# A change to a kernel

A Trainium2 kernel in raw Bass. Each change is traced through the code before it is run; then its result is given, and at the end why.

## The inputs

From the reference program:

~~~python
D_MODEL = 1024
BATCH = 1
SEQ = 256
DEPTH = 2
GRID_W = 64
CTX_LEN = 256
EPS = 1e-6
N_MOD = 6
SSD_HEADS = 16
SSD_HEAD_DIM = 64
SSD_INNER = SSD_HEADS * SSD_HEAD_DIM
SSD_GROUPS = 4
SSD_STATE = 128
SSD_CONV = 5
SSD_CHUNK = 128
SSD_BC = SSD_GROUPS * SSD_STATE
SSD_CONV_DIM = SSD_INNER + 2 * SSD_BC
SSD_STATE_COLS = SSD_CONV_DIM + 2 * SSD_HEADS
CF_CH = 1024
CF_KERNEL = 31
AB_IN = SSD_INNER + SSD_STATE_COLS + 2 * CF_CH
AB_OUT = SSD_INNER + CF_CH
HG_HEADS = 8
HG_DK = 128
HG_DV = D_MODEL // HG_HEADS
HG_KEY = HG_HEADS * HG_DK
HG_VAL = HG_HEADS * HG_DV
HG_CHUNK = 64
HG_IN = HG_KEY + 2 * HG_VAL + 2 * HG_KEY
N_EXPERTS = 16
N_EXPERT_GROUPS = 4
EXPERTS_PER_GROUP = N_EXPERTS // N_EXPERT_GROUPS
TOP_K = 2
D_EXPERT = 512
N_EVEN = (DEPTH + 1) // 2
N_ODD = DEPTH // 2
ROPE_THETA = 10000.0
NORM_EPS = 1e-6
NEG_INF = -1e30
TINY = 1e-30
D_FF = 2816
Q_BLOCK = 128
MLA_HEADS = 8
MLA_NOPE = 64
MLA_ROPE = 32
MLA_V = 64
MLA_Q_LORA = 256
MLA_KV_LORA = 128
GLA_HEADS = 4
def setup_inputs(seed=0):
    out = dict(first_inputs(seed))
    for name, value in second_inputs(seed + 1).items():
        if name != "x":
            out[name + "_2"] = value
    return out
def setup_inputs(seed=0):
    import zlib
    import numpy as np
    out = dict(_drawn_inputs(seed))
    spreads = {}
    factors = {'hg_lb': 4.181,
     'ffn_norm_2': 3.403,
     'mix_norm_2': 3.073,
     'mla_q_norm_2': 8.0,
     'mla_kv_norm_2': 8.0,
     'gla_b_a_2': 3.239,
     'gla_out_norm_2': 7.05,
     'nsa_pos_k_2': 8.0,
     'final_norm_2': 8.039,
     'nsa_pos_v_2': 8.0}
    for name, (base, spread) in spreads.items():
        noise = np.random.default_rng([zlib.crc32(name.encode()), seed]).standard_normal(out[name].shape)
        drawn = base * np.exp(spread * noise) if base else spread * noise
        out[name] = jnp.asarray(drawn.astype(out[name].dtype))
    for name, factor in factors.items():
        out[name] = (out[name] * factor).astype(out[name].dtype)
    return out
~~~

## The kernel

This version passes the check below. Parts that the changes do not touch are left out, as marked.

~~~python
from contextlib import ExitStack, contextmanager
import numpy as np
import concourse.bass as bass
from concourse import mybir
F32 = mybir.dt.float32
F32R = mybir.dt.float32r
U32 = mybir.dt.uint32
ALU = mybir.AluOpType
ACT = mybir.ActivationFunctionType
AX = mybir.AxisListType
P = 128
D = 1024
KD = D // P
SEQ = 256
TT = 2 * SEQ
NT = TT // P
# ... lines 17 to 26 left out
    VCOL[_name] = _n
    _n += _w
NV = _n
# ... lines 30 to 36 stand in the diff
    RCOL[_name] = _n
    _n += _w
NROUTE = _n
# ... lines 40 to 48 left out
class Ring:
    def __init__(self, nc, ctx):
        self.buf, self.landed, self.queue, self.sent, self.used, self.free_at = {}, {}, {}, {}, {}, {}
        for a, n in (("A", 4096), ("B", 4096), ("C", 2048), ("D", 2048)):
            self.buf[a] = ctx.enter_context(nc.sbuf_tensor(f"weights_{a}", [P, n], F32))
# ... lines 54 to 57 left out
    def load(self, sp, area, after, sem=None):
# ... lines 59 to 68 left out
def stage(nc, names):
    handles = {name: nc.alloc_semaphore(name=f"{name}_{nc.next_id()}") for name in names.split()}
    with nc.Block() as block:
        yield block, handles
    nc.clear_and_free_semaphores(list(handles.values()))
    nc.all_engine_barrier()
def chain(eng, sem, base=0):
    n = [0]
    def link(ins):
        n[0] += 1
        ins.then_inc(sem, 1)
        eng.wait_ge(sem, base + n[0])
        return n[0]
    return link
class Program:
    def __init__(self, nc, ctx, d, out):
        self.nc, self.ctx, self.d, self.out = nc, ctx, d, out
        sb = self.sb
        self.ring = Ring(nc, ctx)
        self.open_residual()
        self.H = sb(ctx, "normed", [P, KD, TT])
# ... lines 90 to 93 left out
        self.ps = ctx.enter_context(nc.psum_tensor("ps", [P, 8, 512], F32))
# ... lines 95 to 99 left out
    def sb(self, ctx, name, shape, dt=F32, side=None):
        return ctx.enter_context(self.nc.sbuf_tensor(f"{name}_{self.nc.next_id()}", shape, dt, side=side))
    def open_residual(self):
        self.residual = ExitStack()
        self.X = self.sb(self.residual, "residual", [P, KD, TT], F32, "right")
# ... lines 105 to 108 left out
    def c(self, name, n=P, p=P, off=0):
        c = CCOL[name] + off
        return self.cst[0:p, c:c + n]
# ... lines 112 to 153 left out
        nc, ring, ps, mod, d, cond = self.nc, self.ring, self.ps, self.mod, self.d, self.cond
# ... lines 155 to 228 left out
    def credit(self, engine, sem, column=1):
# ... lines 230 to 235 left out
    def rms_norm(self, src, dst, chunks, tokens, scale, shift=None, permuted=False, eps=None):
        nc, ps = self.nc, self.ps
        halves = [(c, slice(c * SEQ, (c + 1) * SEQ)) for c in range(tokens // SEQ)]
        with ExitStack() as ctx:
# ... lines 240 to 242 left out
            with stage(nc, "squared summed rooted inverted scaled shifted") as (block, s):
                @block.scalar
                def _(act):
# ... lines 246 to 250 left out
                    nc.scalar.activation(root[:], ps[:, 0, 0:tokens], ACT.Sqrt, bias=self.eps[:, 0:1],
                                         scale=1.0 / (chunks * P)).then_inc(s["rooted"], 1)
                    if shift is not None:
                        for k in range(chunks):
                            act.wait_ge(s["scaled"], (k + 1) * len(halves))
                            for c, t in halves:
                                nc.scalar.activation(dst(k, t), dst(k, t), ACT.Identity,
                                                     bias=shift(k, c)).then_inc(s["shifted"], 1)
                @block.tensor
                def _(pe):
                    for k in range(chunks):
                        pe.wait_ge(s["squared"], k + 1)
                        nc.tensor.matmul(ps[:, 0, 0:tokens], self.c("ones"), sq[:, k % 2, :],
                                         start=(k == 0), stop=(k == chunks - 1)).then_inc(s["summed"], 1)
# ... lines 265 to 293 left out
    def out_projection(self, panels, kchunks, rhs, layer, tokens, permuted=False, scale=None):
        nc, ring, ps, X = self.nc, self.ring, self.ps, self.X
        per = 4096 // kchunks // P
        SLOTS, AHEAD, PK = 4, 3, 8
        parts = kchunks // PK
        pieces = KD * parts
# ... lines 300 to 329 left out
                def _(sp):
                    for i, area in enumerate(panels):
                        ring.load(sp, area, per * parts * (i + 1), s["lo_done"])
# ... lines 333 to 385 left out
    def even_in(self, Z, XBC, U, dt_tok, LA):
        nc, ring, ps, H = self.nc, self.ring, self.ps, self.H
# ... lines 388 to 390 left out
        GATED, STATE = 16, 32
# ... lines 392 to 489 left out
                def _(sp):
                    sp.dma_start(wdt[:].rearrange("p k n -> p (k n)"), self.d["w_dt"]).then_inc(s["wdt_in"], 16)
                    sp.dma_start(drow[:], self.d["ssd_rows"].partition_broadcast(P)).then_inc(s["rows_in"], 16)
                    for i, area in enumerate(areas):
                        for h in range(4):
                            ring.load(sp, "CD"[h % 2], 4 * i + h + 1, s["m_used"])
                        ring.load(sp, area, 8 * (i + 1), s["lo_done"])
# ... lines 497 to 553 left out
                def _(pool):
                    nc.gpsimd.memset(U[:], 0.0).then_inc(s["u_zeroed"], 1)
                    nc.gpsimd.memset(XBC[:], 0.0).then_inc(s["x_zeroed"], 1)
# ... lines 557 to 649 left out
        nc, ps, H = self.nc, self.ps, self.H
# ... lines 651 to 656 left out
                def _(sp):
                    sp.dma_start(self.X[:].rearrange("p k t -> p (k t)"), self.d["x"]).then_inc(s["x_in"], 16)
                    sp.wait_ge(s["x_in"], 16)
# ... lines 660 to 696 left out
        nc, ps = self.nc, self.ps
# ... lines 698 to 700 left out
        orders = [[2, 3, 0, 1], [3, 2, 1, 0]]
        steps = [(d, t) for d in range(2) for t in orders[d]]
# ... lines 703 to 715 left out
                            last = nc.tensor.transpose(ps[:, i % 4, t * P:(t + 1) * P], xbc(i, t), self.c("ident"))
# ... lines 717 to 911 left out
                def _(dve):
                    for k in range(KD):
                        nc.vector.tensor_tensor(Z[:, k, :], Z[:, k, :], Y[:, k, :], ALU.mult).then_inc(s["gated"], 1)
# ... lines 915 to 930 left out
        nc, H = self.nc, self.H
        with stage(nc, "hi_done lo_done") as (block, s):
            @block.scalar
            def _(act):
                for k in range(KD):
                    nc.scalar.activation(hi[:, k, :], H[:, k, 0:tokens], ACT.Copy).then_inc(s["hi_done"], 1)
            @block.vector
            def _(dve):
                for k in range(KD):
                    dve.wait_ge(s["hi_done"], k + 1)
                    nc.vector.tensor_tensor(lo[:, k, :], H[:, k, 0:tokens], hi[:, k, :].bitcast(F32), ALU.subtract).then_inc(s["lo_done"], 1)
# ... lines 942 to 947 left out
        nc, ring, ps, X, H, d = self.nc, self.ring, self.ps, self.X, self.H, self.d
# ... lines 949 to 956 left out
        order, at = [], {}
# ... lines 958 to 1014 left out
            hid = self.sb(ctx, "hidden", [P, 512])
# ... lines 1016 to 1143 left out
                            last = nc.tensor.transpose(ps[:, HB, c * P:(c + 1) * P], hid[:, c * P:(c + 1) * P], self.c("ident"))
# ... lines 1145 to 1390 left out
        nc, ring, ps, X, H, d = self.nc, self.ring, self.ps, self.X, self.H, self.d
# ... lines 1392 to 1408 left out
        order, at = [], {}
# ... lines 1410 to 1461 left out
            hid = self.sb(ctx, "hidden", [P, 512])
# ... lines 1463 to 1601 left out
                            last = nc.tensor.transpose(ps[:, HB, c * P:(c + 1) * P], hid[:, c * P:(c + 1) * P], self.c("ident"))
# ... lines 1603 to 1804 left out
        nc, ring, ps, H = self.nc, self.ring, self.ps, self.H
# ... lines 1806 to 1821 left out
                def _(sp):
                    sp.dma_start(rows[:].rearrange("p l n -> p (l n)"), self.d["lb_rows"].partition_broadcast(P)).then_inc(s["rows_in"], 16)
                    for i, area in enumerate(areas):
                        ring.load(sp, area, KD * (i + 1), s["lo_done"])
# ... lines 1826 to 1926 left out
            def _(act):
                for t in range(NT):
                    nc.scalar.activation(LF[:, t, :], K[:, t, :], ACT.Ln).then_inc(s["ln_done"], 1)
            @block.vector
            def _(dve):
                for t in range(NT):
                    dve.wait_ge(s["ln_done"], t + 1)
                    nc.vector.tensor_scalar(K[:, t, :], K[:, t, :], -1.0, 1.0, ALU.mult, ALU.add).then_inc(s["k_done"], 1)
    def recurrence(self, units, lf, kt, kall, q, v, v2, mids, out, context):
        nc, ps, H = self.nc, self.ps, self.H
# ... lines 1937 to 1978 left out
                            last = nc.tensor.transpose(ps[:, KT, t * P:(t + 1) * P], kt(u, t), self.c("ident"))
# ... lines 1980 to 2113 left out
        nc, ps = self.nc, self.ps
# ... lines 2115 to 2127 left out
                def _(pe):
                    for j in range(pairs):
                        pe.wait_ge(s["squared"], j + 1)
                        nc.tensor.matmul(ps[:, j, :], self.c("ones"), sq[:, j, :, :].rearrange("p h t -> p (h t)"),
                                         start=True, stop=True).then_inc(s["summed"], 1)
# ... lines 2133 to 2164 left out
        nc, ps, X, R = self.nc, self.ps, self.X, self.R
# ... lines 2166 to 2172 left out
                def _(sp):
                    sp.dma_start(grow[:], self.d["final_rows"][0].partition_broadcast(P)).then_inc(s["gain_in"], 16)
# ... lines 2175 to 2194 left out
                    nc.vector.tensor_tensor(rstd[:], ssq[:, :, 0], ssq[:, :, 1], ALU.add).then_inc(s["summed"], 1)
# ... lines 2196 to 2205 left out
        nc, ps, R, H = self.nc, self.ps, self.R, self.H
# ... lines 2207 to 2237 left out
                        nc.vector.tensor_scalar(diag[:, t, :], self.c("ident"), rstd[:, t:t + 1], None, ALU.mult).then_inc(s["diag_made"], 1)
# ... lines 2239 to 2241 left out
    def row_projection(self, panels, rhs):
        nc, ring, ps, R = self.nc, self.ring, self.ps, self.R
        SLOTS, LEAD = 6, 5
# ... lines 2245 to 2254 left out
                def _(sp):
                    for i, area in enumerate(panels):
                        ring.load(sp, area, 4 * (i + 1), s["lo_done"])
# ... lines 2258 to 2304 left out
    def feed_forward(self, n):
        nc, ring, ps, R = self.nc, self.ring, self.ps, self.R
        BLOCKS, SLOTS, LEAD = 11, 6, 5
        used = {a: ring.used[a] for a in "ABCD"}
        order, at = [], {}
# ... lines 2310 to 2323 left out
        with ExitStack() as ctx:
# ... lines 2325 to 2329 left out
            hid = self.sb(ctx, "hidden", [P, 2, 256])
# ... lines 2331 to 2336 left out
            with stage(nc, "x_turned xh_done xl_done squared rooted inverted hi_done lo_done used silu_done hid_done hid_turned "
                           "hh_done hl_done added") as (block, s):
                @block.sync
                def _(sp):
                    for m, (kind, b, j) in enumerate(order):
                        if j == (3 if kind == "GU" else 1):
                            ring.load(sp, area_of(kind, b), m + 1, s["lo_done"])
# ... lines 2344 to 2347 left out
                            last = nc.tensor.transpose(ps[:, k, t * P:(t + 1) * P], R[:, t, k * P:(k + 1) * P], self.c("ident"))
# ... lines 2349 to 2432 left out
                def _(dve):
                    V = nc.vector
                    def lo(m):
# ... lines 2436 to 2443 left out
                    def hidden(b):
# ... lines 2445 to 2489 left out
                def _(sp):
                    sp.dma_start(pos[:], self.d["positions"].partition_broadcast(P)).then_inc(s["pos_in"], 16)
# ... lines 2492 to 2509 left out
                def _(act):
                    act.wait_ge(s["link"], 2 + 7 + 8)
                    nc.scalar.activation(sin, sin, ACT.Sin).then_inc(s["sines"], 1)
                    nc.scalar.activation(cos, cos, ACT.Sin).then_inc(s["sines"], 1)
    def rotate(self, jobs, cos, sin, swap):
        nc, ps = self.nc, self.ps
        with ExitStack() as ctx:
            part = self.sb(ctx, "rotated", [P, 2, 2, SEQ])
            with stage(nc, "swapped sin_done cos_done done") as (block, s):
                def wide(t, n):
                    return t.unsqueeze(1).to_broadcast([P, n, SEQ])
# ... lines 2521 to 2530 left out
                def _(dve):
                    for i, x in enumerate(jobs):
# ... lines 2533 to 2536 left out
                        nc.vector.tensor_tensor(part[:, i % 2, 0:n, :], ps[:, i % 2, 0:n * SEQ].rearrange("p (n t) -> p n t", n=n),
                                                wide(sin, n), ALU.mult).then_inc(s["sin_done"], 1)
# ... lines 2539 to 2541 left out
                @block.gpsimd
                def _(pool):
                    for i, x in enumerate(jobs):
# ... lines 2545 to 2703 stand in the diff
    def hybrid_mixer(self):
        nc, ring, ps, H = self.nc, self.ring, self.ps, self.H
        base = ring.chunks
        GAC = 3
        with ExitStack() as ctx:
# ... lines 2709 to 2711 left out
            GK = self.sb(ctx, "gla_k", [P, 2, SEQ])
# ... lines 2713 to 2724 left out
                def _(sp):
                    for dst, name in ((uq[:].rearrange("p k n -> p (k n)"), "w_uq"), (uk[:], "w_uk"), (uv[:], "w_uv"), (a2[:], "w_a2")):
                        sp.dma_start(dst, self.d[name]).then_inc(s["loaded"], 16)
                    sp.dma_start(ba[:], self.d["gla_ba"].partition_broadcast(P)).then_inc(s["loaded"], 16)
                    for i, area in enumerate(areas):
                        ring.load(sp, area, base + (4 * (i + 1) if i < 3 else 14))
# ... lines 2731 to 2781 left out
                            V.tensor_scalar(GQ[:, 2 * m + half, :], ps[:, m, 0:SEQ], self.c("half", 1, off=half), 0.125,
                                            ALU.mult, ALU.mult).then_inc(s["dve_read"], 1)
# ... lines 2784 to 2800 left out
            with ExitStack() as gla:
                spec = dict(units=[(h, 0) for h in range(4)], lf=lambda u, t: LA[:, t, (u // 2) * P:(u // 2 + 1) * P],
                            kt=lambda u, t: GK[:, t, (u // 2) * P:(u // 2 + 1) * P],
# ... lines 2804 to 2812 left out
            Q = self.sb(ctx, "mla_q", [P, 8, SEQ])
            K = self.sb(ctx, "mla_k", [P, 8, SEQ])
            V_ = self.sb(ctx, "mla_v", [P, 2, 512])
# ... lines 2816 to 2818 left out
            with stage(nc, "products act_read dve_read kr_done") as (block, s):
# ... lines 2820 to 2836 left out
                def _(act):
                    for h in range(8):
                        act.wait_ge(s["products"], 2 * h + 1)
                        nc.scalar.activation(Q[:, h, :], ps[:, 2 * (h % 2), 0:SEQ], ACT.Copy).then_inc(s["act_read"], 1)
                @block.vector
                def _(dve):
                    nc.vector.tensor_scalar(KR[:, 0, :], C[:, GAC, :], self.c("rot_rows", 1), None, ALU.mult).then_inc(s["kr_done"], 1)
                    for h in range(8):
                        dve.wait_ge(s["products"], 2 * h + 2)
                        nc.vector.tensor_copy(K[:, h, :], ps[:, 2 * (h % 2) + 1, 0:SEQ]).then_inc(s["dve_read"], 1)
                    for t in range(2):
                        dve.wait_ge(s["products"], 17 + t)
                        nc.vector.tensor_copy(V_[:, t, :], ps[:, 4 + t, :]).then_inc(s["dve_read"], 1)
            self.rope_tables(cos[:], sin[:], 0)
            self.rotate([Q[:, 2 * j:2 * j + 2, :] for j in range(4)] + [KR[:]], cos[:], sin[:], self.c("swap_mla"))
            with stage(nc, "added") as (block, s):
# ... lines 2853 to 2861 stand in the diff
        base = ring.chunks
# ... lines 2863 to 2869 stand in the diff
            VC = self.sb(ctx, "value_cmp", [P, 4, 64])
            GT = self.sb(ctx, "branch_gates", [P, 2, 48])
            cos = self.sb(ctx, "cos", [P, SEQ])
# ... lines 2873 to 2879 stand in the diff
                CM = self.sb(inner, "cmp_masked", [P, 2, 4, SEQ])
                with stage(nc, "w_in act_read dve_read g_sum g_done") as (block, s):
                    def dve_count(j):
# ... lines 2883 to 2917 left out
                    def _(act):
                        for n in range(8):
                            act.wait_ge(ring.chunk_done, base + n + 1)
                            nc.scalar.activation(QR[:, n, :], ps[:, n % 6, 0:SEQ], ACT.Copy).then_inc(s["act_read"], 1)
                        act.wait_ge(s["g_sum"], 1)
                        nc.scalar.activation(GT[:].rearrange("p t n -> p (t n)"), ps[:, 6, 0:96], ACT.Sigmoid).then_inc(s["g_done"], 1)
                    @block.vector
                    def _(dve):
                        for n in range(8, 16):
# ... lines 2927 to 2930 left out
                            else:
                                kv, pair = divmod(n - 12, 2)
                                for half in range(2):
                                    nc.vector.tensor_scalar(CM[:, kv, 2 * pair + half, :], ps[:, n % 6, 0:SEQ],
                                                            self.c("half", 1, off=half), None, ALU.mult).then_inc(s["dve_read"], 1)
# ... lines 2936 to 2939 left out
                self.rotate([QR[:, 2 * j:2 * j + 2, :] for j in range(4)] + [K[:, 2 * j:2 * j + 2, :] for j in range(2)],
                            cos[:], sin[:], self.c("swap_nsa"))
                FL = self.sb(inner, "windows", [P, 2, 4, NC, 32])
# ... lines 2943 to 2949 stand in the diff
                        nc.vector.memset(VC[:], 0.0).then_inc(s["vc_zero"], 1)
                        for kv in range(2):
                            pe_ = self.v(("pos_k", "pos_v")[kv], 0, 32)
# ... lines 2953 to 2957 left out
                                    nc.vector.scalar_tensor_tensor(out=o, in0=pos, scalar=self.c("half", 1, off=g % 2),
                                                                   in1=x[:, part_:part_ + NC, :], op0=ALU.mult,
                                                                   op1=ALU.add).then_inc(s["windows"], 1)
                        dve.wait_ge(s["k_sum"], 1)
                        nc.vector.tensor_copy(kraw[:], ps[:, 2, 0:4 * NC]).then_inc(s["k_copied"], 1)
# ... lines 2963 to 2971 left out
                        nc.vector.tensor_copy(VC[0:NC, :, :], ps[0:NC, 3, 0:256].rearrange("p (g n) -> p g n", g=4)).then_inc(s["k_copied"], 1)
                    @block.tensor
                    def _(pe):
# ... lines 2975 to 2981 left out
                        nc.tensor.matmul(ps[:, 2, 0:4 * NC], W2[:, 0, :], hid[:, 0, :], start=True, stop=True).then_inc(s["k_sum"], 1)
                        pe.wait_ge(s["silu_done"], 2)
# ... lines 2984 to 2986 left out
                        last.then_inc(s["v_sum"], 1)
                        pe.wait_ge(s["k_copied"], 1)
                        nc.tensor.matmul(ps[:, 4, 0:4 * NC], self.c("swap_nsa"), kraw[:], start=True, stop=True).then_inc(s["swapped"], 1)
                    @block.scalar
                    def _(act):
# ... lines 2992 to 3008 stand in the diff
        with ExitStack() as ctx:
            grow = self.sb(ctx, "final_gain_row", [P, D])
            sq = self.sb(ctx, "squares", [P, 2, D])
# ... lines 3012 to 3014 left out
            with stage(nc, "gain_in squared rooted inverted normed stored") as (block, s):
                @block.sync
                def _(sp):
                    sp.dma_start(grow[:], self.d["final_rows"][1].partition_broadcast(P)).then_inc(s["gain_in"], 16)
                    for t in range(2):
                        sp.wait_ge(s["normed"], t + 1)
                        sp.dma_start(self.out[t * P:(t + 1) * P, :], out[:, t, :]).then_inc(s["stored"], 16)
                    sp.wait_ge(s["stored"], 32)
                @block.scalar
                def _(act):
                    for t in range(2):
                        nc.scalar.activation(sq[:, t, :], R[:, t, :], ACT.Square, accum_out=ssq[:, t:t + 1]).then_inc(s["squared"], 1)
                    for t in range(2):
                        act.wait_ge(s["squared"], t + 1)
                        nc.scalar.activation(rstd[:, t:t + 1], ssq[:, t:t + 1], ACT.Sqrt, bias=self.eps[:, 0:1],
                                             scale=1.0 / D).then_inc(s["rooted"], 1)
# ... lines 3031 to 3042 left out
            def _(sp):
                sp.dma_start(self.out, self.X[:].rearrange("p k t -> p (k t)")).then_inc(s["stored"], 16)
                sp.wait_ge(s["stored"], 16)
def pack_panels(w, cols):
    k, n = w.shape
    return np.ascontiguousarray(w.reshape(k // P, P, n // cols, cols).transpose(2, 1, 0, 3)).reshape(n // cols, P, -1)
# ... lines 3049 to 3051 left out
def constants():
    c = np.zeros((P, NCONST), np.float32)
    i = np.arange(P)
    def put(name, a):
        c[:a.shape[0], CCOL[name]:CCOL[name] + a.shape[1]] = a
# ... lines 3057 to 3068 left out
    put("tie", np.tile((j[None, :] < j[:, None]).reshape(1, 16), (P, 1)))
    put("pair_sum", np.tile(np.eye(32)[:, 0:16], (4, 1)))
# ... lines 3071 to 3079 left out
    for name, starts, half in (("swap_mla", (64,), 16), ("swap_nsa", (0, 64), 32)):
        s = np.zeros((P, P), np.float32)
        for at in starts:
            for m in range(half):
                s[at + m + half, at + m] = -1.0
                s[at + m, at + m + half] = 1.0
        put(name, s)
    tri = np.where(i[None, :] <= i[:, None], 0.0, -1e30)
    put("causal_add", np.concatenate([np.zeros((P, P)), tri], 1))
    n = np.arange(16)
# ... lines 3090 to 3095 stand in the diff
    i, e = np.arange(P), np.arange(16)
    for name, a in (("route_row", i), ("route_base", P * e), ("route_over", P * (15 - e)), ("half_base", 64 * e), ("half_over", 64 * (15 - e)),
                    ("route_before", (e[None, :] < e[:, None]).reshape(-1)), ("tile_first", P * np.arange(24))):
        c[:, RCOL[name]:RCOL[name] + len(a)] = a
    c[:, RCOL["token_id"]:RCOL["token_id"] + 4] = i[:, None] + P * np.arange(4)[None, :]
    return c
def arrays_of(x):
# ... lines 3103 to 3164 left out
    w2 = [np.asarray(x[n])[0] for n in ("nsa_ck_w2_2", "nsa_cv_w2_2")]
    a["cmp_w2"] = np.concatenate([np.concatenate([w, w], 1) for w in w2], 1)
    w = np.asarray(x["nsa_w_in_2"])[0]
    wq = w[:, :1024].reshape(D, 2, 2, 4, 64).transpose(0, 1, 3, 2, 4).reshape(D, 1024)
# ... lines 3169 to 3175 stand in the diff
        p = Program(nc, ctx, d, out)
        p.plan()
        everything(p, stages)
# ... lines 3179 to 3226 left out
~~~

## The check

Each version is built for the chip and then run in the instruction-level simulator with its race detector on. The run must end, and the outputs must be finite and agree with the reference within bounds. A version can fail by a data race, a semaphore race, a deadlock, NaN or inf, wrong values, a read of memory that it has not written, or a refusal by the build. The simulator fills memory that was never written with NaN and refuses most reads of bytes that still belong to an earlier tile. The race detector takes semaphore waits and drains, with what follows from them, as order. Queue order serves between TensorE's matmuls and transposes, except in the row-tile case below; on another engine it does not order a compute instruction's write after an earlier compute instruction's read, whatever the distance. It also counts as data races, when nothing orders them, two engines on one PSUM bank and 32-partition quadrant, reads included; two matmuls from different row tiles of one tiling mode into one bank and quadrant; and two Pool instructions in which different Q7 cores both read or both write the same 16 partitions, the cores being counted from each operand's start partition. A wait on an engine's compute instruction covers its earlier compute instructions. Most reads of SBUF or PSUM bytes last written under another tensor's name are refused, padding included.

## Change 1, to the kernel above

~~~diff
--- before.py
+++ after.py
@@ -30,7 +30,8 @@
 ROWS = [("router_b", 64), ("dt_bias", 32), ("a_log", 32), ("pos", SEQ)]
 CONSTS = [("ident", P), ("ones", P), ("upper", P), ("lower", P), ("up64", P), ("lo64", P),
           ("xup64", P), ("xlo64", P), ("upper_x", P), ("lower_x", P), ("tie", 16), ("half", 2), ("ropef", 2), ("pair_sum", 16),
-          ("swap_mla", P), ("swap_nsa", P), ("rot_rows", 1), ("causal_add", 2 * P), ("cmp_mask", 32), ("cmp_add", 32)]
+          ("swap_mla", P), ("swap_nsa", P), ("rot_rows", 1), ("causal_add", 2 * P), ("cmp_mask", 32), ("cmp_add", 32),
+          ("cmp_spread", P), ("cmp_block", 8)]
 ROUTING = [("route_row", P), ("route_base", 16), ("route_over", 16), ("half_base", 16), ("half_over", 16), ("route_before", 256), ("tile_first", 24), ("token_id", 4)]
 RCOL, _n = {}, 0
 for _name, _w in ROUTING:
@@ -2545,159 +2546,216 @@
                         n = x.shape[1]
                         pool.wait_ge(s["swapped"], i + 1)
                         nc.gpsimd.tensor_tensor(x, x, wide(cos, n), ALU.mult).then_inc(s["cos_done"], 1)
-    def attention(self, heads, q, keys, values, scale, out, compressed=None, weights=None):
+    def attention(self, n, nb, queries, keys, values, scale, out, compressed=None, gates=None):
         nc, ps = self.nc, self.ps
-        nb = keys(0).shape[1]
         NC = 15
-        comp0 = nb * SEQ
-        width = comp0 + (P if compressed else 0)
-        na = nb + (1 if compressed else 0)
-        units = [(h, t) for h in range(heads) for t in range(2)]
+        units = [(c, t) for c in range(n) for t in range(2)]
         N = len(units)
         with ExitStack() as ctx:
-            PR = self.sb(ctx, "probs", [P, 2, width])
-            PT = self.sb(ctx, "probs_t", [P, 2, width])
-            negmax = self.sb(ctx, "neg_max", [P, 2, 4])
-            total = self.sb(ctx, "total", [P, 2, 4])
-            with stage(nc, "scores_done masked maxed exp_done link scaled transposed pt_copied summed o_copied") as (block, s):
-                def wide(t):
-                    return (t + 1) * P
+            PR = self.sb(ctx, "probs", [P, 2, 2, nb, SEQ])
+            PT = self.sb(ctx, "probs_t", [P, 2, 4 * nb * P])
+            DG = self.sb(ctx, "diagonals", [P, 2, 2 * nb, P])
+            negmax = self.sb(ctx, "neg_max", [P, 2, 2 * nb])
+            total = self.sb(ctx, "total", [P, 2, 2 * nb])
+            if compressed:
+                CP = self.sb(ctx, "cmp_probs", [P, 2, 16, 16])
+                CT = self.sb(ctx, "cmp_probs_t", [P, 4, P])
+                VB = self.sb(ctx, "cmp_value_blocks", [P, 16, 64])
+                ctot = self.sb(ctx, "cmp_total", [P, 2, 16])
+            with stage(nc, "scores_done masked maxed exp_done link scaled transposed pt_copied summed o_copied "
+                           "c_scores c_ready c_exp c_scaled c_turned ct_copied v_spread v_blocks") as (block, s):
                 def pieces(u):
-                    h, t = units[u]
-                    all_ = [(b * SEQ + kt * P, values(h, b, kt)) for b in range(nb) for kt in range(t + 1)]
-                    if compressed:
-                        all_.append((comp0, compressed[1](h)))
-                    return all_
+                    c, t = units[u]
+                    return [(a, b, kt) for a in range(2) for b in range(nb) for kt in range(t + 1)]
+                def view(buf, t):
+                    return buf.rearrange("p a b k -> p (a b) k")[:, :, 0:(t + 1) * P]
+                def score_bank(u, a):
+                    return ps[:, 2 * (u % 2) + a, 0:nb * SEQ]
                 @block.tensor
                 def _(pe):
                     def scores(u):
-                        h, t = units[u]
+                        c, t = units[u]
                         if u >= 2:
                             pe.wait_ge(s["masked"], u - 1)
-                        W = wide(t)
+                        W = (t + 1) * P
                         for b in range(nb):
-                            last = nc.tensor.matmul(ps[:, u % 2, b * SEQ:b * SEQ + W], q(h)[:, t * P:(t + 1) * P],
-                                                    keys(h)[:, b, 0:W], start=True, stop=True)
-                        if compressed:
-                            last = nc.tensor.matmul(ps[:, 2 + u % 2, 0:NC], q(h)[:, t * P:(t + 1) * P], compressed[0](h),
-                                                    start=True, stop=True)
+                            for a in range(2):
+                                last = nc.tensor.matmul(score_bank(u, a)[:, b * SEQ:b * SEQ + W], queries(c, a)[:, t * P:(t + 1) * P],
+                                                        keys(c, a)[:, b, 0:W], start=True, stop=True)
                         last.then_inc(s["scores_done"], 1)
+                    def compressed_scores():
+                        for t in range(2):
+                            for c in range(n):
+                                for a in range(2):
+                                    h = 8 * (c // 4) + 4 * a + c % 4
+                                    last = nc.tensor.matmul(ps[:, 7, t * SEQ + 16 * h:t * SEQ + 16 * h + NC], queries(c, a)[:, t * P:(t + 1) * P],
+                                                            compressed[0](c, a), start=True, stop=True)
+                        last.then_inc(s["c_scores"], 1)
+                        nc.tensor.matmul(ps[:, 6, SEQ:2 * SEQ], self.c("cmp_spread", P, p=NC), compressed[1],
+                                         start=True, stop=True).then_inc(s["v_spread"], 1)
+                    def compressed_turns():
+                        pe.wait_ge(s["c_scaled"], 1)
+                        for i in range(4):
+                            last = nc.tensor.transpose(ps[:, 7, i * P:(i + 1) * P],
+                                                       CP[:, i // 2, 8 * (i % 2):8 * (i % 2) + 8, :].rearrange("p h n -> p (h n)"), self.c("ident"))
+                        last.then_inc(s["c_turned"], 1)
                     def transposes(u):
                         pe.wait_ge(s["scaled"], u + 1)
                         if u >= 1:
                             pe.wait_ge(s["pt_copied"], u)
-                        for i, (col, _) in enumerate(pieces(u)):
-                            last = nc.tensor.transpose(ps[:, 4 + i // 4, (i % 4) * P:(i % 4 + 1) * P],
-                                                       PR[:, u % 2, col:col + P], self.c("ident"))
+                        for i, (a, b, kt) in enumerate(pieces(u)):
+                            last = nc.tensor.matmul(ps[:, 4 + i // 4, (i % 4) * P:(i % 4 + 1) * P], PR[:, u % 2, a, b, kt * P:(kt + 1) * P],
+                                                    DG[:, u % 2, a * nb + b, :], start=True, stop=True)
                         last.then_inc(s["transposed"], 1)
                     def product(u):
-                        h, t = units[u]
+                        c, t = units[u]
                         pe.wait_ge(s["pt_copied"], u + 1)
                         if u >= 2:
                             pe.wait_ge(s["o_copied"], u - 1)
-                        lo = 64 * (h % 2)
-                        js = pieces(u)
-                        for i, (_, val) in enumerate(js):
-                            last = nc.tensor.matmul(ps[lo:lo + 64, 6 + u % 2, 0:P], val, PT[:, u % 2, i * P:(i + 1) * P],
-                                                    start=(i == 0), stop=(i == len(js) - 1))
+                        if compressed and u == 0:
+                            pe.wait_ge(s["ct_copied"], 1)
+                            pe.wait_ge(s["v_blocks"], 2)
+                        at = {p: i for i, p in enumerate(pieces(u))}
+                        steps = [(b, kt) for b in range(nb) for kt in range(t + 1)]
+                        for i, (b, kt) in enumerate(steps):
+                            for a in range(2):
+                                j = at[a, b, kt]
+                                last = nc.tensor.matmul(ps[64 * a:64 * a + 64, 6, (u % 2) * P:(u % 2 + 1) * P], values(c, a, b, kt),
+                                                        PT[:, u % 2, j * P:(j + 1) * P], start=(i == 0),
+                                                        stop=(i == len(steps) - 1 and not compressed))
+                        if compressed:
+                            for a in range(2):
+                                h = 8 * (c // 4) + 4 * a + c % 4
+                                last = nc.tensor.matmul(ps[64 * a:64 * a + 64, 6, (u % 2) * P:(u % 2 + 1) * P], VB[:, h, :],
+                                                        CT[:, 2 * t + h // 8, :], start=False, stop=True)
                         last.then_inc(s["summed"], 1)
                     scores(0)
+                    if compressed:
+                        compressed_scores()
                     scores(1)
                     for u in range(N):
                         if u + 2 < N:
                             scores(u + 2)
                         transposes(u)
+                        if compressed and u == 0:
+                            compressed_turns()
                         if u >= 1:
                             product(u - 1)
                     product(N - 1)
                 @block.vector
                 def _(dve):
                     V = nc.vector
-                    linked = [0]
-                    def link(ins):
-                        linked[0] += 1
-                        ins.then_inc(s["link"], 1)
-                        dve.wait_ge(s["link"], linked[0])
+                    link = chain(dve, s["link"])
                     def mask_and_max(u):
-                        h, t = units[u]
-                        W, b2 = wide(t), u % 2
+                        c, t = units[u]
+                        W, b2 = (t + 1) * P, u % 2
                         dve.wait_ge(s["scores_done"], u + 1)
                         if u >= 2:
                             dve.wait_ge(s["transposed"], u - 1)
-                        pr = PR[:, b2, 0:comp0].rearrange("p (b k) -> p b k", b=nb)[:, :, 0:W]
-                        sc = ps[:, u % 2, 0:comp0].rearrange("p (b k) -> p b k", b=nb)[:, :, 0:W]
-                        if compressed:
-                            link(V.scalar_tensor_tensor(out=PR[:, b2, comp0:comp0 + NC], in0=ps[:, 2 + u % 2, 0:NC], scalar=scale,
-                                                        in1=self.c("cmp_add", NC, off=16 * t), op0=ALU.mult, op1=ALU.add))
-                        V.scalar_tensor_tensor(out=pr, in0=sc, scalar=scale,
-                                               in1=self.c("causal_add", W, off=P * (1 - t)).unsqueeze(1).to_broadcast([P, nb, W]),
-                                               op0=ALU.mult, op1=ALU.add).then_inc(s["masked"], 1)
+                        pr = view(PR[:, b2], t)
+                        sc = ps[:, 2 * b2:2 * b2 + 2, 0:nb * SEQ].rearrange("p a (b k) -> p a b k", b=nb)
+                        for a in range(2):
+                            ins = V.scalar_tensor_tensor(out=PR[:, b2, a, :, 0:W], in0=sc[:, a, :, 0:W], scalar=scale,
+                                                         in1=self.c("causal_add", W, off=P * (1 - t)).unsqueeze(1).to_broadcast([P, nb, W]),
+                                                         op0=ALU.mult, op1=ALU.add)
+                            if a == 0:
+                                link(ins)
+                        ins.then_inc(s["masked"], 1)
                         dve.wait_ge(s["masked"], u + 1)
                         if u >= 2:
-                            dve.wait_ge(s["exp_done"], na * (u - 1))
-                        if compressed:
-                            V.tensor_reduce(negmax[:, b2, nb:nb + 1], PR[:, b2, comp0:comp0 + NC], AX.X, ALU.max, negate=True)
-                        V.tensor_reduce(negmax[:, b2, 0:nb], pr, AX.X, ALU.max, negate=True).then_inc(s["maxed"], 1)
+                            dve.wait_ge(s["exp_done"], 2 * nb * (u - 1))
+                        V.tensor_reduce(negmax[:, b2, :], pr, AX.X, ALU.max, negate=True).then_inc(s["maxed"], 1)
                     def normalise(u):
-                        h, t = units[u]
-                        W, b2 = wide(t), u % 2
-                        dve.wait_ge(s["exp_done"], na * (u + 1))
-                        pr = PR[:, b2, 0:comp0].rearrange("p (b k) -> p b k", b=nb)[:, :, 0:W]
-                        tt = total[:, b2, 0:na]
-                        if compressed:
-                            pc = PR[:, b2, comp0:comp0 + NC]
-                            link(V.tensor_tensor(pc, pc, self.c("cmp_mask", NC, off=16 * t), ALU.mult))
-                            link(V.tensor_reduce(total[:, b2, nb:nb + 1], pc, AX.X, ALU.add))
+                        c, t = units[u]
+                        b2 = u % 2
+                        dve.wait_ge(s["exp_done"], 2 * nb * (u + 1))
+                        tt = total[:, b2, :]
                         link(V.tensor_scalar(tt, tt, 1e-30, None, ALU.max))
                         link(V.reciprocal(tt, tt))
-                        if weights:
-                            link(V.tensor_tensor(tt, tt, weights(h, t), ALU.mult))
-                        if compressed:
-                            V.tensor_scalar(pc, pc, total[:, b2, nb:nb + 1], None, ALU.mult)
-                        V.tensor_tensor(pr, pr, total[:, b2, 0:nb].unsqueeze(2).to_broadcast([P, nb, W]), ALU.mult).then_inc(s["scaled"], 1)
+                        if gates:
+                            link(V.tensor_tensor(tt.rearrange("p (a b) -> p a b", a=2), tt.rearrange("p (a b) -> p a b", a=2), gates[0](c, t), ALU.mult))
+                        V.tensor_tensor(DG[:, b2], self.c("ident").unsqueeze(1).to_broadcast([P, 2 * nb, P]),
+                                        tt.unsqueeze(2).to_broadcast([P, 2 * nb, P]), ALU.mult).then_inc(s["scaled"], 1)
+                    def compressed_max():
+                        dve.wait_ge(s["c_scores"], 1)
+                        sc = ps[:, 7, :].rearrange("p (t h n) -> p t h n", t=2, n=16)
+                        for t in range(2):
+                            link(V.scalar_tensor_tensor(out=CP[:, t, :, 0:NC], in0=sc[:, t, :, 0:NC], scalar=scale,
+                                                        in1=self.c("cmp_add", NC, off=16 * t).unsqueeze(1).to_broadcast([P, 16, NC]),
+                                                        op0=ALU.mult, op1=ALU.add))
+                        both = CP[:].rearrange("p t h n -> p (t h) n")
+                        top = ctot[:].rearrange("p t h -> p (t h)")
+                        link(V.tensor_reduce(top, both[:, :, 0:NC], AX.X, ALU.max))
+                        V.tensor_tensor(both[:, :, 0:NC], both[:, :, 0:NC], top.unsqueeze(2).to_broadcast([P, 32, NC]),
+                                        ALU.subtract).then_inc(s["c_ready"], 1)
+                    def compressed_shares():
+                        dve.wait_ge(s["c_exp"], 1)
+                        both = CP[:].rearrange("p t h n -> p (t h) n")
+                        top = ctot[:].rearrange("p t h -> p (t h)")
+                        for t in range(2):
+                            link(V.tensor_tensor(CP[:, t, :, 0:NC], CP[:, t, :, 0:NC],
+                                                 self.c("cmp_mask", NC, off=16 * t).unsqueeze(1).to_broadcast([P, 16, NC]), ALU.mult))
+                        link(V.tensor_reduce(top, both[:, :, 0:NC], AX.X, ALU.add))
+                        link(V.tensor_scalar(top, top, 1e-30, None, ALU.max))
+                        link(V.reciprocal(top, top))
+                        link(V.tensor_tensor(ctot[:], ctot[:], gates[1], ALU.mult))
+                        V.tensor_tensor(both[:, :, 0:NC], both[:, :, 0:NC], top.unsqueeze(2).to_broadcast([P, 32, NC]),
+                                        ALU.mult).then_inc(s["c_scaled"], 1)
+                    def value_blocks():
+                        dve.wait_ge(s["v_spread"], 1)
+                        blocks = self.c("cmp_block", 8).rearrange("p (a q) -> p a q", a=2).unsqueeze(3).to_broadcast([P, 2, 4, 64])
+                        for f in range(2):
+                            rep = ps[:, 6, SEQ + f * P:SEQ + (f + 1) * P].rearrange("p (a d) -> p a d", a=2)
+                            V.tensor_tensor(VB[:, 8 * f:8 * f + 8, :].rearrange("p (a q) d -> p a q d", a=2),
+                                            rep.unsqueeze(2).to_broadcast([P, 2, 4, 64]), blocks, ALU.mult).then_inc(s["v_blocks"], 1)
                     if compressed:
-                        link(V.memset(PR[:], 0.0))
+                        link(V.memset(CP[:], 0.0))
                     mask_and_max(0)
+                    if compressed:
+                        compressed_max()
                     for u in range(N):
                         if u + 1 < N:
                             mask_and_max(u + 1)
                         normalise(u)
+                        if compressed and u == 0:
+                            compressed_shares()
+                            value_blocks()
                 @block.scalar
                 def _(act):
                     def exps(u):
-                        h, t = units[u]
-                        W, b2 = wide(t), u % 2
+                        c, t = units[u]
+                        W, b2 = (t + 1) * P, u % 2
                         act.wait_ge(s["maxed"], u + 1)
                         if u >= 2:
                             act.wait_ge(s["scaled"], u - 1)
-                        for b in range(nb):
-                            pr = PR[:, b2, b * SEQ:b * SEQ + W]
-                            nc.scalar.activation(pr, pr, ACT.Exp, bias=negmax[:, b2, b:b + 1],
-                                                 accum_out=total[:, b2, b:b + 1]).then_inc(s["exp_done"], 1)
-                        if compressed:
-                            pc = PR[:, b2, comp0:comp0 + NC]
-                            nc.scalar.activation(pc, pc, ACT.Exp, bias=negmax[:, b2, nb:nb + 1]).then_inc(s["exp_done"], 1)
+                        for a in range(2):
+                            for b in range(nb):
+                                pr, i = PR[:, b2, a, b, 0:W], a * nb + b
+                                nc.scalar.activation(pr, pr, ACT.Exp, bias=negmax[:, b2, i:i + 1],
+                                                     accum_out=total[:, b2, i:i + 1]).then_inc(s["exp_done"], 1)
                     def copy_transposed(u):
-                        n = len(pieces(u))
+                        w = P * len(pieces(u))
                         act.wait_ge(s["transposed"], u + 1)
                         if u >= 2:
                             act.wait_ge(s["summed"], u - 1)
-                        m = min(n, 4)
-                        ins = nc.scalar.activation(PT[:, u % 2, 0:m * P], ps[:, 4, 0:m * P], ACT.Copy)
-                        if n > 4:
-                            ins = nc.scalar.activation(PT[:, u % 2, 4 * P:5 * P], ps[:, 5, 0:P], ACT.Copy)
-                        ins.then_inc(s["pt_copied"], 1)
+                        nc.scalar.activation(PT[:, u % 2, 0:w], ps[:, 4:6, :].rearrange("p a n -> p (a n)")[:, 0:w], ACT.Copy).then_inc(s["pt_copied"], 1)
                     def copy_output(u):
-                        h, t = units[u]
-                        lo = 64 * (h % 2)
+                        c, t = units[u]
                         act.wait_ge(s["summed"], u + 1)
-                        nc.scalar.activation(out(h)[lo:lo + 64, t * P:(t + 1) * P], ps[lo:lo + 64, 6 + u % 2, 0:P],
+                        nc.scalar.activation(out(c)[:, t * P:(t + 1) * P], ps[:, 6, (u % 2) * P:(u % 2 + 1) * P],
                                              ACT.Copy).then_inc(s["o_copied"], 1)
                     exps(0)
+                    if compressed:
+                        act.wait_ge(s["c_ready"], 1)
+                        both = CP[:].rearrange("p t h n -> p (t h) n")[:, :, 0:NC]
+                        nc.scalar.activation(both, both, ACT.Exp).then_inc(s["c_exp"], 1)
                     for u in range(N):
                         if u + 1 < N:
                             exps(u + 1)
                         copy_transposed(u)
+                        if compressed and u == 0:
+                            act.wait_ge(s["c_turned"], 1)
+                            nc.scalar.activation(CT[:].rearrange("p i n -> p (i n)"), ps[:, 7, :], ACT.Copy).then_inc(s["ct_copied"], 1)
                         if u >= 1:
                             copy_output(u - 1)
                     copy_output(N - 1)
@@ -2853,9 +2911,9 @@
                 @block.vector
                 def _(dve):
                     nc.vector.tensor_tensor(K[:], K[:], KR[:].to_broadcast([P, 8, SEQ]), ALU.add).then_inc(s["added"], 1)
-            self.attention(8, lambda h: Q[:, h, :], lambda h: K[:, h:h + 1, :],
-                           lambda h, b, kt: V_[:, kt, h * 64:(h + 1) * 64], float(np.float32(96.0) ** np.float32(-0.5)),
-                           lambda h: H[:, h // 2, 0:SEQ])
+            self.attention(4, 1, lambda c, a: Q[:, 2 * c + a, :], lambda c, a: K[:, 2 * c + a:2 * c + a + 1, :],
+                           lambda c, a, b, kt: V_[:, kt, (2 * c + a) * 64:(2 * c + a + 1) * 64],
+                           float(np.float32(96.0) ** np.float32(-0.5)), lambda c: H[:, c, 0:SEQ])
         self.row_projection("BA", lambda k: H[:, k, 0:SEQ])
     def sparse_mixer(self):
         nc, ring, ps, H = self.nc, self.ring, self.ps, self.H
@@ -2863,7 +2921,7 @@
         areas = "BABAB"
         NC = 15
         with ExitStack() as ctx:
-            Q = self.sb(ctx, "nsa_q", [P, 16, SEQ])
+            QR = self.sb(ctx, "nsa_q", [P, 8, SEQ])
             K = self.sb(ctx, "nsa_k", [P, 4, SEQ])
             V = self.sb(ctx, "nsa_v", [P, 2, 512])
             KC = self.sb(ctx, "key_cmp", [P, 4, NC])
@@ -2873,7 +2931,6 @@
             sin = self.sb(ctx, "sin", [P, SEQ])
             self.rope_tables(cos[:], sin[:], 1)
             with ExitStack() as inner:
-                QR = self.sb(inner, "nsa_q_raw", [P, 8, SEQ])
                 wg = self.sb(inner, "w_branch_gates", [P, KD, 48])
                 W1 = self.sb(inner, "w_cmp1", [P, 2, 4096])
                 W2 = self.sb(inner, "w_cmp2", [P, 2, P])
@@ -2943,7 +3000,7 @@
                 hid = self.sb(inner, "cmp_hidden", [P, 2, 4 * NC])
                 kraw = self.sb(inner, "cmp_key_raw", [P, 4 * NC])
                 part = self.sb(inner, "cmp_key_part", [P, 4 * NC])
-                with stage(nc, "windows hidden silu_done k_sum v_sum k_copied swapped link q_masked vc_zero") as (block, s):
+                with stage(nc, "windows hidden silu_done k_sum v_sum k_copied swapped link vc_zero") as (block, s):
                     @block.vector
                     def _(dve):
                         link = chain(dve, s["link"])
@@ -2992,17 +3049,15 @@
                         for kv in range(2):
                             act.wait_ge(s["hidden"], kv + 1)
                             nc.scalar.activation(hid[:, kv, :], ps[:, kv, 0:4 * NC], ACT.Silu).then_inc(s["silu_done"], 1)
-                    @block.gpsimd
-                    def _(pool):
-                        for h in range(16):
-                            g = h // 4
-                            nc.gpsimd.tensor_scalar(Q[:, h, :], QR[:, (g // 2) * 4 + h % 4, :], self.c("half", 1, off=g % 2), None,
-                                                    ALU.mult).then_inc(s["q_masked"], 1)
-            self.attention(16, lambda h: Q[:, h, :], lambda h: K[:, 2 * (h // 8):2 * (h // 8) + 2, :],
-                           lambda h, b, kt: V[:, kt, b * SEQ + (h // 4) * 64:b * SEQ + (h // 4 + 1) * 64], 0.125,
-                           lambda h: H[:, h // 2, 0:SEQ],
-                           compressed=(lambda h: KC[:, h // 4, :], lambda h: VC[:, h // 4, :]),
-                           weights=lambda h, t: GT[:, t, 3 * h:3 * h + 3])
+            def half(a):
+                return slice(64 * a, 64 * a + 64)
+            by_group = GT[:].rearrange("p t (g q n) -> p t g q n", g=4, n=3)
+            self.attention(8, 2, lambda c, a: QR[half(a), c, :], lambda c, a: K[half(a), 2 * (c // 4):2 * (c // 4) + 2, :],
+                           lambda c, a, b, kt: V[:, kt, b * SEQ + (2 * (c // 4) + a) * 64:b * SEQ + (2 * (c // 4) + a + 1) * 64], 0.125,
+                           lambda c: H[:, c, 0:SEQ],
+                           compressed=(lambda c, a: KC[half(a), 2 * (c // 4) + a, :], VC[0:NC, :, :].rearrange("p g d -> p (g d)")),
+                           gates=(lambda c, t: by_group[:, t, 2 * (c // 4):2 * (c // 4) + 2, c % 4, 0:2],
+                                  GT[:].rearrange("p t (h n) -> p t h n", n=3)[:, :, :, 2]))
         self.row_projection("AB", lambda k: H[:, k, 0:SEQ])
     def finish(self):
         nc, R = self.nc, self.R
@@ -3090,6 +3145,8 @@
     seen = np.concatenate([(16 * n[None, :] + 31 <= i[:, None] + P * t) & (n < 15)[None, :] for t in range(2)], 1)
     put("cmp_mask", seen)
     put("cmp_add", np.where(seen, 0.0, -1e30))
+    put("cmp_spread", (np.arange(P)[None, :] % 16 == i[:, None]) & (i[:, None] < 15))
+    put("cmp_block", np.arange(8)[None, :] == i[:, None] // 16)
     return c
 def routing_constants():
     c = np.zeros((P, NROUTE), np.float32)
@@ -3169,7 +3226,8 @@
     a["nsa_in"] = pack_panels(np.concatenate(
         [wq, w[:, 1536:1792], w[:, 2048:2304], w[:, 1024:1536], w[:, 1792:2048], w[:, 2304:2560]], 1), 512)
     a["nsa_g"] = np.ascontiguousarray(w[:, 2560:2608].reshape(D, 16, 3)[:, :, [1, 2, 0]].reshape(KD, P, 48).transpose(1, 0, 2)).reshape(P, KD * 48)
-    a["nsa_out"] = pack_panels(np.asarray(x["nsa_w_out_2"])[0], 512)
+    by_pair = np.asarray(x["nsa_w_out_2"])[0].reshape(2, 2, 4, 64, D).transpose(0, 2, 1, 3, 4).reshape(D, D)
+    a["nsa_out"] = pack_panels(by_pair, 512)
     return a
 def build(nc, d, out, stages=None):
     with ExitStack() as ctx:
~~~

### Trace

1. The hunks, in order.
- CONSTS gains `cmp_spread` (128 columns) and `cmp_block` (8).
- `attention` is rewritten around head pairs `(c, a)`. New buffers are `DG`, `CP`, `CT`, `VB`, `ctot`; `PR` and `PT` change shape. Scores use banks `2 * (u % 2) + a`, transposes banks 4 and 5 as matmuls against `DG`, the product bank 6 at columns `(u % 2) * P`, compressed scores bank 7, the value spread bank 6 columns 256:512. Eight semaphores are new.
- The `hybrid_mixer` call passes n=4, nb=1, full 128-partition queries.
- `sparse_mixer`: `Q` is removed and `QR` moves from `inner` to `ctx`.
- `q_masked` and the Pool block are removed. The call passes n=8, nb=2 with 64-partition operands `half(a)`.
- `constants` fills the two new tables. `nsa_out` rows are permuted by pair.

2. Order of use. `hybrid_mixer` stands before `sparse_mixer` in the file. The call order is in left-out lines. Both call `attention`, so the first call is traced with n=4, nb=1, N=8, no `compressed`.

3. Scores, banks 0 to 3. Unit u writes banks 0,1 (u even) or 2,3 (u odd). `scores(u)` waits `masked >= u - 1`, the increment on the second `scalar_tensor_tensor` of unit u-2; the first is linked before it. For u=2 it needs 1, unit 0's read of banks 0,1. For u=7 it needs 6, unit 5's read of banks 2,3. The DVE read waits `scores_done >= u + 1`. These banks are ordered both ways.

4. `PR` and `DG` slots. `mask_and_max(u)` waits `transposed >= u - 1`, so the PE has read `PR[:, b2]` and `DG[:, b2]` of unit u-2. `normalise(u)` follows on DVE, so its write of `DG[:, b2]` is covered by the same wait. `exps(u)` waits `scaled >= u - 1` before rewriting `total`. `negmax` is rewritten after `exp_done >= 2 * nb * (u - 1)`; with 2·nb increments per unit, that is all of unit u-2 (u=2, nb=1: 2). `view` reads only columns 0:W, which were just written.

5. Banks 4 and 5. `pieces(u)` has 2·nb·(t+1) entries: 2 or 4 for nb=1, 4 or 8 for nb=2. `PT` holds 4·nb·128 columns, 512 or 1024, which fits. `transposes(u)` waits `pt_copied >= u`, and `copy_transposed(u)` waits `transposed >= u + 1` and `summed >= u - 1`. Each matmul is `start=True, stop=True` on disjoint columns, and nothing accumulates there. The product PR.T @ diag gives the scaled transpose.

6. Bank 6. Before the change the output went to `ps[lo:lo + 64, 6 + u % 2, 0:P]`, so consecutive units used different banks. Now `product(u)` writes `ps[64 * a:64 * a + 64, 6, (u % 2) * P:(u % 2 + 1) * P]` for a=0,1, all four quadrants of bank 6. `copy_output(u)` reads `ps[:, 6, (u % 2) * P:(u % 2 + 1) * P]`, also all four quadrants. The wait in `product` is unchanged: `if u >= 2: pe.wait_ge(s["o_copied"], u - 1)`, which covers `copy_output(u - 2)` only. Does anything else order `product(u)` against `copy_output(u - 1)`?
- PE order: transposes(0), transposes(1), product(0), transposes(2), product(1), and so on.
- ACT order: exps(0), exps(1), copy_transposed(0), exps(2), copy_transposed(1), copy_output(0), exps(3), copy_transposed(2), copy_output(1), and so on.
- `product(1)` waits `pt_copied >= 2`. That is `copy_transposed(1)`, which stands before `copy_output(0)` on ACT, so it covers nothing later.
- `transposes(2)`, ahead of it on the PE, waits `pt_copied >= 2` and `scaled >= 3`. `normalise(2)` waits `exp_done >= 6`, that is exps(2), also before `copy_output(0)`. But DVE runs `mask_and_max(3)` before `normalise(2)`. It waits `transposed >= 2`, `exp_done >= 4` and `scores_done >= 4`, none of which follows `copy_output(0)`.
- In the other direction `copy_output(0)` waits only `summed >= 1`, which is product(0).
So the PE write of bank 6 columns 128:256 and the ACT read of columns 0:128 have no order.

7. Middle and last trips. `product(4)` waits `pt_copied >= 5` and `o_copied >= 3`, which covers copy_output(0..2). `copy_output(3)` comes after `copy_transposed(4)` on ACT and waits `summed >= 4`. `transposes(5)` needs exps(5), which precedes `copy_transposed(4)`. The pair is unordered. `product(7)` waits `pt_copied >= 8` and `o_copied >= 6`, while `copy_output(6)` is the seventh increment. That pair is unordered too. The Trainium skill, PSUM — Partial Sum Buffer, states that a different address in the same bank and quadrant still collides, and the check counts two engines on one bank and quadrant as a data race. The race arises at u=1 in either call.

8. Accumulation flags in bank 6. The a=0 group uses quadrants 0,1 and a=1 uses quadrants 2,3, so each `start=(i == 0)` clears only the bits of its own quadrants. The compressed matmuls with `start=False` follow their group directly and add. The spread at columns 256:512 is written before product(0), and a later `start` clears bits only, not data.

9. The sparse call, other PSUM accesses.
- `scores`: a=0 and a=1 are different row tiles but write different banks.
- `compressed_scores`: a=0 reads partitions 0:64 and a=1 partitions 64:128, and both write `ps[:, 7, ...]` back to back with no wait. The check counts two matmuls from different row tiles of one tiling mode into one bank and quadrant as a race when nothing orders them. This is a second fault of the same class.
- `value_blocks` reads bank 6 on DVE after `v_spread >= 1`; product(0) waits `v_blocks >= 2`, so that pair is ordered.
- `compressed_turns` waits `c_scaled`, which follows `compressed_max`'s reads of bank 7 on DVE. The `CT` copy waits `c_turned`, and product(0) waits `ct_copied`.

10. Unwritten bytes. `compressed_max` reads only `0:NC` of each 16-column group in bank 7. `CP` is zeroed by a linked memset, so column 15 is 0 when transposed. `QR` is written under its own name before `rotate`. The spread reads `VC[0:NC]`, which the copy writes. The removed Pool block had no printed waits, and nothing printed waits on `q_masked`.

11. Legality and space. Matmul outputs are at most 256 columns inside one bank. `compressed[1]` is [15, 256] against `cmp_spread` [15, 128]. Each DVE operation has at most one PSUM input. The sparse call's buffers take about 8+8+4+2+2+4 KiB per partition, against 16 KiB freed with `Q`. The full total cannot be formed from the printed lines.

12. Deadlock. On the PE, `compressed_turns` after transposes(0) needs `c_scaled`. That needs `c_exp`, which ACT issues after exps(0) and `c_ready`. `c_ready` needs `c_scores`, issued early on the PE. No cycle forms.

13. Weighing. No printed operand breaks a build rule. The bank 6 conflict between `product(1)` and `copy_output(0)` lacks an ordering wait on every schedule and is met in the first `attention` call. The row-tile conflict in bank 7 is of the same class. The forecast is a data race on PSUM bank 6.

Verdict before the run: it fails with a data race (chance of passing: 3 in 100).

### Result

The version failed with a data race.

~~~text
PsumBankConflict: PSUM bank conflict (core 0): PE WRITE(ps) and the earlier Activation READ(ps) both use PSUM bank 6, partitions 0-31, and nothing orders them: the earlier instruction is Activation instruction #1292 and engine PE is only synchronized with Activation instructions through #1291.
Prior Instruction I-22148 : ACT Activation wait:S[summed_21909]>=1 out=[dt.float32@normed_50_set:[[4096, 128], [1, 128]]] in=[dt.float32@ps_set+3072:[[4096, 128], [1, 128]], 0, 1, 0] func=ActivationFunctionType.Copy  update:S[o_copied_21910]++1
Current Instruction I-21952 :  PE Matmult wait:S[pt_copied_21908]>=2 out=[dt.float32@ps_set+3200:[[4096, 64], [1, 128]]] in=[dt.float32@probs_t_21897_set+512:[[1024, 128], [1, 128]], dt.float32@mla_v_21581_set:[[1024, 128], [1, 64]]] start_tensor_calc=True stop_tensor_calc=False tile_size=(128, 64) tile_position=(0, 0) 
~~~

## Trying a fix

Step 6 found it: instruction I-21952 is `product(1)`'s write at `ps` column 3200 (bank 6, column 128), past only `pt_copied` >= 2; ACT's #1292, I-22148, is `copy_output(0)` at column 3072. The row-tile fault of step 9 in bank 7 is mended too.

~~~diff
--- before.py
+++ after.py
@@ -2585,11 +2585,13 @@
                         last.then_inc(s["scores_done"], 1)
                     def compressed_scores():
-                        for t in range(2):
-                            for c in range(n):
-                                for a in range(2):
+                        for a in range(2):
+                            if a == 1:
+                                pe.wait_ge(s["c_scores"], 1)
+                            for t in range(2):
+                                for c in range(n):
                                     h = 8 * (c // 4) + 4 * a + c % 4
                                     last = nc.tensor.matmul(ps[:, 7, t * SEQ + 16 * h:t * SEQ + 16 * h + NC], queries(c, a)[:, t * P:(t + 1) * P],
                                                             compressed[0](c, a), start=True, stop=True)
-                        last.then_inc(s["c_scores"], 1)
+                            last.then_inc(s["c_scores"], 1)
                         nc.tensor.matmul(ps[:, 6, SEQ:2 * SEQ], self.c("cmp_spread", P, p=NC), compressed[1],
                                          start=True, stop=True).then_inc(s["v_spread"], 1)
@@ -2611,6 +2613,6 @@
                         c, t = units[u]
                         pe.wait_ge(s["pt_copied"], u + 1)
-                        if u >= 2:
-                            pe.wait_ge(s["o_copied"], u - 1)
+                        if u >= 1:
+                            pe.wait_ge(s["o_copied"], u)
                         if compressed and u == 0:
                             pe.wait_ge(s["ct_copied"], 1)
@@ -2678,5 +2680,5 @@
                                         tt.unsqueeze(2).to_broadcast([P, 2 * nb, P]), ALU.mult).then_inc(s["scaled"], 1)
                     def compressed_max():
-                        dve.wait_ge(s["c_scores"], 1)
+                        dve.wait_ge(s["c_scores"], 2)
                         sc = ps[:, 7, :].rearrange("p (t h n) -> p t h n", t=2, n=16)
                         for t in range(2):
~~~

`product(u)` now follows `copy_output(u - 1)`, whose own wait, `summed` >= u, is met by the earlier `product(u - 1)`, so no cycle forms. In bank 7 the a=1 matmuls start after the a=0 ones have completed, and the Vector engine waits for both increments. No buffer is added. The remaining risk is a hidden fault in the sparse call, which the failing run likely never reached; its printed orders, index maps and gates recount correctly. Chance of passing: 85 in 100.

The patched version passed the check.

The run confirms both orders together, in the simulator and not on a chip; no run tested the bank 7 hunk alone. The patch cures the fault: while the output stays in bank 6, `product(u)` and `copy_output(u - 1)` have to be ordered, and the patch puts the write after the read. It gives up that overlap, and that of the two row tiles' compressed matmuls. Alternating banks `6 + u % 2`, as before the change, would be another place to mend this pair.

## Why change 1 failed

The deciding rule is in the message and in the Trainium skill, PSUM — Partial Sum Buffer: two engines on one bank and quadrant collide even at disjoint columns, raising `PSUM_COLLISION`, with mostly wrong data for the reader. So on a chip the run would end with an error, and its output would likely be wrong, whenever the two overlap. Before the change `6 + u % 2` kept neighbouring units in different banks, so a wait on unit u-2 was enough.

The trace in hindsight. Step 6 decided it: it found the exact pair reported. Step 11 is right in "about 8+8+4+2+2+4 KiB", which sums to 28, and misleading in what it sets against it. The "16 KiB freed with `Q`" omits that `QR`, 8 KiB, now lives through the call, so that saving is 8; it also omits the 10 KiB of the old `PR` and `PT`. Step 2 left the call order open; `mla_v` in the message confirms that the `hybrid_mixer` call failed. That the run started shows that the build accepted the kernel. The bank 7 conflict of step 9 was not reported by the failing run, and the patched version orders it as well.

To carry over. When a double-buffered PSUM output moves from two banks into two column ranges of one bank on the same quadrants, check that the write of unit u and the other engine's read of unit u-1 are ordered, as by a wait of the writer on that read, since a wait on unit u-2 only served while the banks alternated.
